# A change to a kernel

A Trainium2 kernel in Tile. Each change is traced through the code before it is run; then its result is given, and at the end why.

## The inputs

From the reference program:

~~~python
D_MODEL = 2048
BATCH = 1
SEQ = 256
DEPTH = 1
MLA_HEADS = 16
MLA_Q_RANK = 512
MLA_KV_RANK = 512
MLA_NOPE = 128
MLA_ROPE = 64
MLA_V = 128
MLA_QK_DIM = MLA_NOPE + MLA_ROPE
ROPE_THETA = 10000.0
FOX_HEADS = 16
FOX_HEAD_DIM = 128
FOX_FORGET_BIAS = 2.0
MLA_WIDTH = MLA_HEADS * MLA_V
FOX_WIDTH = FOX_HEADS * FOX_HEAD_DIM
MIX_WIDTH = MLA_WIDTH + FOX_WIDTH
Q_BLOCK = 128
PEER_HEADS = 8
PEER_QUERY_DIM = 256
PEER_HALF = PEER_QUERY_DIM // 2
PEER_N_KEYS = 128
PEER_N_EXPERTS = PEER_N_KEYS * PEER_N_KEYS
PEER_TOPK = 16
PEER_BLOCK = 128
NORM_EPS = 1e-6
IN_SPLIT_SIZES = (MLA_Q_RANK, MLA_KV_RANK, MLA_ROPE,
                  FOX_WIDTH, FOX_WIDTH, FOX_WIDTH, FOX_HEADS,
                  MLA_WIDTH, FOX_WIDTH)
IN_WIDTH = sum(IN_SPLIT_SIZES)
IN_SPLIT_POINTS = tuple(sum(IN_SPLIT_SIZES[:i + 1]) for i in range(len(IN_SPLIT_SIZES) - 1))
DEPTH_2 = 2
D_MIX = D_MODEL
A_HEADS = 4
A_HEAD_DIM = 128
A_QK_HALF = A_HEAD_DIM // 2
D_A = A_HEADS * A_HEAD_DIM
def setup_inputs(seed=0):
    out = dict(first_inputs(seed))
    for name, value in second_inputs(seed + 1).items():
        if name != "x":
            out[name + "_2"] = value
    return out
def setup_inputs(seed=0):
    import zlib
    import numpy as np
    out = dict(_drawn_inputs(seed))
    spreads = {}
    factors = {'mix_norm_g': 3.51,
     'b_gate': 6.904,
     'mla_q_latent_g': 7.251,
     'mla_kv_latent_g': 6.288,
     'mla_q_norm_g': 7.778,
     'mla_k_norm_g': 7.678,
     'fox_q_norm_g': 5.106,
     'fox_k_norm_g': 5.751,
     'diff_lambda_2': 6.771,
     'diff_head_gain_2': 30.409,
     'conv_b_2': 8.0,
     'conv_ln_g_2': 31.742,
     'conv_ln_b_2': 28.775}
    for name, (base, spread) in spreads.items():
        noise = np.random.default_rng([zlib.crc32(name.encode()), seed]).standard_normal(out[name].shape)
        drawn = base * np.exp(spread * noise) if base else spread * noise
        out[name] = __import__('jax').numpy.asarray(drawn.astype(out[name].dtype))
    for name, factor in factors.items():
        out[name] = (out[name] * factor).astype(out[name].dtype)
    return out
~~~

## The kernel

This version passes the check below. Parts that the changes do not touch are left out, as marked.

~~~python
import math
from contextlib import ExitStack
import numpy as np
import concourse.bass as bass
import concourse.tile as tile
from concourse import mybir
from concourse._compat import with_exitstack
F32 = mybir.dt.float32
F32R = mybir.dt.float32r
BF16 = mybir.dt.bfloat16
I32 = mybir.dt.int32
U32 = mybir.dt.uint32
AF = mybir.ActivationFunctionType
OP = mybir.AluOpType
AX = mybir.AxisListType
P, T, D, TB = 128, 256, 2048, 2
# ... lines 17 to 30 left out
class Task:
    def __init__(self, gen, after, at, apart, lane):
        self.gen, self.after, self.apart, self.lane = gen, [a for a in after if a is not None], apart, lane
        self.due = self.end = at + apart
        self.done = self.started = False
class Tasks:
    def __init__(self, apart, most):
        self.queue, self.apart, self.most, self.tick = [], apart, most, 0
        self.gap, self.free = [0, 0, 0, 0], [0, 0, 0, 0]
    def add(self, gen, after=(), apart=None, lane=0):
        t = Task(gen, list(after), self.tick, self.apart if apart is None else apart, lane)
        self.queue.append(t)
        return t
    def ready(self, t):
        return all(a.done and self.tick >= a.end for a in t.after) and self.tick >= t.due
    def step(self):
        self.tick += 1
        for lane in range(4):
            if self.tick < self.free[lane]:
                continue
            running = sum(t.started for t in self.queue if t.lane == lane)
            for t in self.queue:
                if t.lane != lane or (not t.started and running >= self.most) or not self.ready(t):
                    continue
                t.started = True
                self.free[lane] = max(self.free[lane], self.tick - 1) + self.gap[lane]
                wait = next(t.gen, END)
                if wait is END:
                    t.done, t.end = True, self.tick + t.apart
                    self.queue.remove(t)
                else:
                    t.due = max(t.due, self.tick - 1) + (t.apart if wait is None else wait)
                break
    def flush(self, tasks):
        for t in tasks:
            while not t.done:
                self.step()
# ... lines 68 to 82 stand in the diff
    sidep = ctx.enter_context(tc.tile_pool(name="sidep", bufs=4, space=bass.MemoryType.PSUM))
    dram = ctx.enter_context(tc.tile_pool(name="dram", bufs=1, space=bass.MemoryType.DRAM))
    ctx.enter_context(tc.manual_schedule())
    count = [0]
    def nm(s):
        count[0] += 1
        return f"{s}_{count[0]}"
    def s4(shape, dt=F32):
        return s4p.tile([P] + shape, dt, tag="s4", name=nm("s4"))
    def s2(shape, dt=F32):
        return s2p.tile([P] + shape, dt, tag="s2", name=nm("s2"))
    def small(n):
        t = smp.tile([P, 32], F32, tag="sm", name=nm("sm"))
        return t[:, 0:n]
    def kept(shape, dt=F32, name="kept", p=P):
        if name in SHARED:
            return const.tile([p] + shape, dt, name=nm(name), tag=SHARED[name], bufs=2)
# ... lines 100 to 106 left out
    X = res.tile([P, TB, D], F32, name="X")
    ident = kept([128], name="ident")
    A.dma_start(out=ident, in_=a["cst"][:, 0:128])
    warm = s2([512], BF16)
    V.memset(warm, 0.0)
    A.activation(out=small(1), in_=warm[:, 0:1], func=AF.Square)
# ... lines 113 to 117 left out
    A.dma_start(out=vec[:, 0:VEC["cb"]], in_=a["vec"][:, 0:VEC["cb"]])
# ... lines 119 to 121 left out
        A.dma_start(out=causal[:, c0:c0 + 128], in_=a["cst"][:, 128:256])
    halves = kept([2], name="halves")
    V.tensor_reduce(out=halves, in_=ident.rearrange("p (a b) -> p a b", a=2), axis=AX.X, op=OP.add)
    def vcol(name, i=0):
        return vec[:, VEC[name] + i:VEC[name] + i + 1]
    def copy_scaled(dst, src, scale):
        A.activation(out=dst, in_=src, func=AF.Copy, scale=scale)
    def rsqrt(src, n, scale, eps, post=1.0, between=()):
        between = list(between)
        v, y, b = small(n), small(n), small(n)
        V.tensor_scalar(out=v, in0=src, scalar1=scale, scalar2=eps, op0=OP.mult, op1=OP.add)
# ... lines 133 to 142 left out
        if post != 1.0:
            V.tensor_scalar(out=y, in0=y, scalar1=post, scalar2=None, op0=OP.mult)
        return y
    def split(hi, lo, src):
        A.copy(out=hi, in_=src)
        V.tensor_tensor(out=lo, in0=src, in1=hi.bitcast(F32), op=OP.subtract)
    def split_scaled(hi, lo, src, scale):
        A.activation(out=hi, in_=src, func=AF.Copy, scale=scale)
        V.scalar_tensor_tensor(out=lo, in0=src, scalar=scale, in1=hi.bitcast(F32), op0=OP.mult, op1=OP.subtract)
    def split_rows(hi, lo, src, gain, k):
        for i in range(2):
            A.activation(out=hi[:, i, :], in_=src[:, i, :], func=AF.Copy, scale=vcol(gain, k + i))
# ... lines 155 to 157 left out
    def transposed(src_of, n):
        for c in range(0, n, 2):
            pt = side()
            pv = pt.rearrange("p (c t) -> p c t", c=2)
            for i in range(min(2, n - c)):
                for tb in range(TB):
                    PE.transpose(pv[:, i, tb * P:(tb + 1) * P], src_of(c + i, tb), ident)
            yield pv, c
    XT = {}
    def new_xt():
        XT["h"] = res.tile([P, 16, T], F32R, tag="xh", name=nm("xh"))
        XT["l"] = res.tile([P, 16, T], F32R, tag="xl", name=nm("xl"))
    def xt_chunk(kg, gain):
        xh, xl = XT["h"], XT["l"]
        for pv, c in transposed(lambda c, tb: X[:, tb, (kg * 4 + c) * P:(kg * 4 + c + 1) * P], 4):
            k = kg * 4 + c
            if gain is None:
                split(xh[:, k:k + 2, :], xl[:, k:k + 2, :], pv)
            else:
                split_rows(xh[:, k:k + 2, :], xl[:, k:k + 2, :], pv, gain, k)
    tasks = Tasks(4, 4)
    jobs = []
    def passes(ps, lh, ll, kc, wh, wl, start, stop, tbs, low=None):
        for tb in tbs:
            t = slice(tb * P, (tb + 1) * P)
            if low is not True:
                PE.matmul(ps[tb], lhsT=lh[:, kc, t], rhs=wh, start=start, stop=False)
                PE.matmul(ps[tb], lhsT=lh[:, kc, t], rhs=wl, start=False, stop=False)
            if low is not False:
                PE.matmul(ps[tb], lhsT=ll[:, kc, t], rhs=wh, start=False, stop=stop)
    def block_jobs(srcs, post, get=None, pre=None, need=None, mid=None, first_by_token=False, by_token=False,
# ... lines 189 to 191 left out
        for kg, src in enumerate(srcs):
            def mm(c, wh, wl, tbs, low=None, kg=kg):
                lh, ll = own(kg) if own else get() if get else (XT["h"], XT["l"])
                if kg == 0 and c == 0 and tbs[0] == 0 and not low:
                    st["ps"] = [acc(), acc()]
                kc = kg * 4 + c
                passes(st["ps"], lh, ll, c if own else kc, wh, wl, kc == 0, kc == 4 * n - 1, tbs, low)
            def at_end(*tb):
                post(st["ps"], *tb)
            jobs.append(Job(src, mm, pre=(lambda *tb, kg=kg: pre(kg, *tb)) if pre else None,
                            post=at_end if kg == n - 1 else None, need=need if kg == 0 else None,
                            mid=(lambda kg=kg: mid(kg)) if mid else None,
                            by_token=by_token or (first_by_token and kg == 0)))
    def add_jobs(srcs, get, need, first=None, after=None, last_by_token=False):
        for n, src in enumerate(srcs):
            def post(ps, *tbs, n=n):
                c = slice(n * 512, (n + 1) * 512)
                for tb in tbs or range(TB):
                    if first is None:
                        V.tensor_tensor(out=X[:, tb, c], in0=X[:, tb, c], in1=ps[tb], op=OP.add)
                    else:
                        V.scalar_tensor_tensor(out=X[:, tb, c], in0=X[:, tb, c], scalar=first, in1=ps[tb],
                                               op0=OP.mult, op1=OP.add)
                if after:
                    after(n, *tbs)
            block_jobs([src], post, get=get, need=need, by_token=last_by_token and n == len(srcs) - 1)
    S = {}
# ... lines 219 to 225 left out
    def start_sums(kg):
        junk = s2([512])
        for tb in range(TB):
            A.activation(out=junk, in_=X[:, tb, kg * 512:(kg + 1) * 512], func=AF.Square,
                         accum_out=S["xss"][:, 4 * tb + kg:4 * tb + kg + 1])
    def start_norm():
        rx = kept([TB], name="rx")
        tot = small(2)
        V.tensor_reduce(out=tot, in_=S["xss"].rearrange("p (b i) -> p b i", b=TB), axis=AX.X, op=OP.add)
# ... lines 235 to 238 left out
    def latent_post(name, gain):
        def post(ps):
            raw = s4([TB, 512])
            sq = s4([TB, 512])
            ss = small(2)
            for tb in range(TB):
                copy_scaled(raw[:, tb], ps[tb], rx(tb))
                A.activation(out=sq[:, tb], in_=ps[tb], func=AF.Square, scale=rx(tb), accum_out=ss[:, tb:tb + 1])
            r = kept([TB], name="rl")
            V.tensor_copy(out=r, in_=rsqrt(ss, 2, 1.0 / 512, 1e-6))
            S[name + "_r"] = r
            h, l = s4([4, T], F32R), s4([4, T], F32R)
            S[name] = (h, l)
            def work():
                for pv, c in transposed(lambda c, tb: raw[:, tb, c * P:(c + 1) * P], 4):
                    split_rows(h[:, c:c + 2, :], l[:, c:c + 2, :], pv, gain, c)
                yield END
            S[name + "_t"] = tasks.add(work())
        return post
    def rope_tables():
        posi = kept([TB], I32, "posi")
        G.dma_start(out=posi, in_=a["pos"])
        fr = s2([32])
        G.dma_start(out=fr, in_=row_bcast(a["freq"], 0, 32))
        gains = s2([2, 64])
        G.dma_start(out=gains.rearrange("p a b -> p (a b)"), in_=row_bcast(a["ropeg"], 0, 128))
# ... lines 265 to 280 left out
        A.activation(out=c, in_=r, func=AF.Sin, scale=0.5)
        A.activation(out=r, in_=r, func=AF.Sin)
# ... lines 283 to 304 left out
    def small_job():
        st = {}
        def mm(part, wh, wl, tbs):
            if part == 0:
                st["ps"] = acc()[0:80, 0:T]
            ps = st["ps"]
            for c in range(4):
                kc = part * 4 + c
                h, l = wh[:, c * 80:(c + 1) * 80], wl[:, c * 80:(c + 1) * 80]
                PE.matmul(ps, lhsT=h, rhs=XT["h"][:, kc, :], start=kc == 0, stop=False)
                PE.matmul(ps, lhsT=h, rhs=XT["l"][:, kc, :], start=False, stop=False)
                PE.matmul(ps, lhsT=l, rhs=XT["h"][:, kc, :], start=False, stop=kc == 15)
        def post():
            kT = s2([T])
            A.copy(out=kT[0:80, :], in_=st["ps"])
            kp = kept([TB, 80], name="kp")
            def work():
                pt = side()
                for tb in range(TB):
                    PE.transpose(pt[:, tb * 80:(tb + 1) * 80], kT[0:80, tb * P:(tb + 1) * P], ident[0:80, 0:80])
                for tb in range(TB):
                    copy_scaled(kp[:, tb], pt[:, tb * 80:(tb + 1) * 80], rx(tb))
                yield END
            t = tasks.add(work())
            S["key_t"] = tasks.add(key_work(kp), [S["rope_t"], t])
            S["forget_t"] = tasks.add(forget_work(kp), [t])
        jobs.append(Job(a["wsm"], mm, post=post, cols=1280))
    def key_work(kp):
# ... lines 333 to 335 left out
        V.tensor_reduce(out=ssk, in_=sq, axis=AX.X, op=OP.add)
# ... lines 337 to 340 left out
    def forget_work(kp):
        bf = s2([16])
        G.dma_start(out=bf, in_=row_bcast(a["bforget"], 0, 16))
        tri = s4([TB, T])
        G.dma_start(out=tri.rearrange("p b t -> p (b t)"), in_=a["cst"][:, 256:768])
        z, u, lf = s2([TB, 16]), s2([TB, 16]), s2([TB, 16])
        S["fd"] = dram.tile([16, T], F32, name="fd")
        yield
        V.tensor_tensor(out=z, in0=kp[:, :, 64:80], in1=bf[:, None, :].to_broadcast([P, TB, 16]), op=OP.add)
        A.activation(out=u, in_=z, func=AF.Abs)
        A.activation(out=u, in_=u, func=AF.Exp, scale=-1.0)
        A.activation(out=u, in_=u, func=AF.Ln, bias=1.0)
        V.scalar_tensor_tensor(out=lf, in0=z, scalar=0.0, in1=u, op0=OP.min, op1=OP.subtract)
        yield
        pf = side()[0:16, 0:T]
        for tb in range(TB):
            PE.matmul(pf, lhsT=lf[:, tb], rhs=tri[:, tb, :], start=tb == 0, stop=tb == TB - 1)
        F = s2([T])
        A.activation(out=F[0:16], in_=pf, func=AF.Copy, scale=-1.0)
        G.dma_start(out=S["fd"], in_=F[0:16])
        yield END
    def forget_bias(g):
        f, f0 = s4([4, T]), s2([4, P])
        G.dma_start(out=f.rearrange("p h t -> p (h t)"), in_=row_bcast(S["fd"], 4 * g * T, 4 * T))
# ... lines 365 to 367 left out
        V.tensor_tensor(out=f[:, :, P:T], in0=f[:, :, P:T], in1=mask, op=OP.add)
        S["fbias", g] = (f0, f)
        yield END
    def raw_of(ps, scales=None):
        raw = s4([TB, 512])
        for tb in range(TB):
            if scales is None:
# ... lines 375 to 378 left out
    def head_sums(raw, nh, w):
        sq = s4([TB, nh, w])
        rv = raw.rearrange("p b (h d) -> p b h d", h=nh)
        A.activation(out=sq, in_=rv, func=AF.Square)
        ss = small(TB * nh)
        V.tensor_reduce(out=ss, in_=sq.rearrange("p b h d -> p (b h) d"), axis=AX.X, op=OP.add)
        return ss
    def scale_heads(raw, r, nh, w):
        rv = raw.rearrange("p b (h d) -> p b h d", h=nh)
        V.tensor_tensor(out=rv, in0=rv,
                        in1=r.rearrange("p (b h) -> p b h", b=TB)[:, :, :, None].to_broadcast([P, TB, nh, w]),
                        op=OP.mult)
    def exchange(src):
        gt = s4([TB, 4, 4, 32])
        mem = dram.tile([P, TB, 4, P], F32, name=nm("xm"))
        for tb in range(TB):
            V.transpose(out=gt[:, tb].rearrange("p q b c -> p b q c"), in_=src[:, tb])
        G.dma_start(out=mem, in_=gt.rearrange("p t q b c -> p t q (b c)"))
# ... lines 397 to 403 stand in the diff
    def to_heads(raw, *gains):
        back = yield from exchange(raw)
        dsts = [s4([4, T]) for _ in gains]
        for dst, gain in zip(dsts, gains):
            copy_scaled(by_32(dst), back, gain)
        return dsts if len(dsts) > 1 else dsts[0]
    def fox_norm(key, raw, gain, post):
        def work():
            ss = head_sums(raw, 4, P)
            yield
            r = rsqrt(ss, 8, 1.0 / P, 1e-6, post)
            scale_heads(raw, r, 4, P)
            yield
            S[key] = yield from to_heads(raw, gain)
            yield END
        return work()
    def softmax_block(sc, b0, b1, sums):
        pr = s2([384])
        mx, nmax = small(2), small(2)
        parts = ((slice(0, 128), b0), (slice(128, 384), b1))
        for i, (c, bias) in enumerate(parts):
            V.tensor_tensor_reduce(out=pr[:, c], in0=sc[:, c], in1=bias, scale=1.0, scalar=-3.0e38, op0=OP.add,
                                   op1=OP.max, accum_out=mx[:, i:i + 1])
        V.tensor_scalar(out=nmax, in0=mx, scalar1=-1.0, scalar2=None, op0=OP.mult)
        for i, (c, bias) in enumerate(parts):
# ... lines 429 to 445 left out
    def attention(parts, b0, b1, v, y, h):
        sc = side()
        qk(sc, parts)
# ... lines 449 to 455 left out
        for tb in range(TB):
# ... lines 457 to 459 left out
    def qk(sc, parts):
        for q0, k1, o0 in ((0, P, 0), (P, T, P)):
            for i, (q, k) in enumerate(parts):
                PE.matmul(sc[:, o0:o0 + k1], lhsT=q[:, q0:q0 + P], rhs=k[:, 0:k1], start=i == 0,
                          stop=i == len(parts) - 1)
    def fox_group(g):
# ... lines 466 to 473 left out
        def post_v(ps):
            v = raw_of(ps, rx)
            y = s4([TB, 512])
            S["yf", g] = y
            S["yf_t", g] = []
            def head(h):
                qT, kT = S["fq", g], S["fk", g]
                f0, f = S["fbias", g]
                yield from attention([(qT[:, h], kT[:, h])], f0[:, h], f[:, h], v, y, h)
# ... lines 483 to 488 left out
    def rope_q_jobs():
        ssr = kept([TB, 16], name="ssr")
        for b in range(2):
            def post(ps, b=b):
                r = S["cq_r"]
                raw = raw_of(ps, lambda tb: r[:, tb:tb + 1])
                def work():
                    sq = s4([TB, 8, 64])
                    rv = raw.rearrange("p b (h d) -> p b h d", h=8)
                    A.activation(out=sq, in_=rv, func=AF.Square)
                    V.tensor_reduce(out=ssr[:, :, 8 * b:8 * b + 8], in_=sq, axis=AX.X, op=OP.add)
                    yield
                    dst = s4([TB, 8, 64])
                    rotate(dst, rv, 0, 8)
                    S["qrot", b] = dst
                    S["ssr"] = ssr
                    yield END
                S["qrot_t", b] = tasks.add(work(), [S["rope_t"]])
            block_jobs([a["wqr"][b]], post, get=lambda: S["cq"], need=lambda: [S["cq_t"]])
    def mla_group(g):
        keys = {}
        def rope_T(src, apart):
            dst = s4([2, 2, T]) if apart else s2([2, T])
            sv = src.rearrange("p b h d -> p b (h d)")
            for pv, c in transposed(lambda c, tb: sv[:, tb, c * P:(c + 1) * P], 2):
                if not apart:
                    A.copy(out=dst, in_=pv)
                for i in range(2 if apart else 0):
                    copy_scaled(dst[:, :, i], pv, halves[:, i:i + 1])
            return dst
        def post_q(ps):
            r = S["cq_r"]
            raw = raw_of(ps, lambda tb: r[:, tb:tb + 1])
            def work():
                ss = head_sums(raw, 4, P)
                yield
                ssv = ss.rearrange("p (b h) -> p b h", b=TB)
                V.tensor_tensor(out=ssv, in0=ssv, in1=S["ssr"][:, :, 4 * g:4 * g + 4], op=OP.add)
                r = rsqrt(ss, 8, 1.0 / 192, 1e-6, 192 ** -0.5)
                scale_heads(raw, r, 4, P)
                qr = s2([TB, 4, 64])
                V.tensor_tensor(out=qr, in0=S["qrot", g // 2][:, :, 4 * (g % 2):4 * (g % 2) + 4, :],
                                in1=r.rearrange("p (b h) -> p b h", b=TB)[:, :, :, None].to_broadcast([P, TB, 4, 64]),
                                op=OP.mult)
                yield 9
                qr = rope_T(qr, False)
                S["mq", g] = ((yield from to_heads(raw, vcol("mq"))), qr)
                yield END
            keys["q"] = tasks.add(work(), [S["qrot_t", g // 2]])
        def post_k(ps):
            r = S["ckv_r"]
            raw = raw_of(ps, lambda tb: r[:, tb:tb + 1])
            def work():
                ss = head_sums(raw, 4, P)
                yield
                ssv = ss.rearrange("p (b h) -> p b h", b=TB)
                V.tensor_tensor(out=ssv, in0=ssv, in1=S["ssk"][:, :, None].to_broadcast([P, TB, 4]), op=OP.add)
                r = rsqrt(ss, 8, 1.0 / 192, 1e-6)
                scale_heads(raw, r, 4, P)
                kr = s2([TB, 4, 64])
                V.tensor_tensor(out=kr, in0=S["kr"].to_broadcast([P, TB, 4, 64]),
                                in1=r.rearrange("p (b h) -> p b h", b=TB)[:, :, :, None].to_broadcast([P, TB, 4, 64]),
                                op=OP.mult)
                yield 9
                kr = rope_T(kr, True)
                S["mk", g] = ((yield from to_heads(raw, vcol("mk"))), kr)
                yield END
            keys["k"] = tasks.add(work(), [S["key_t"]])
        def post_v(ps):
            r = S["ckv_r"]
            v = raw_of(ps, lambda tb: r[:, tb:tb + 1])
            y = s4([TB, 512])
            S["ym", g] = y
            S["ym_t", g] = []
            def head(h):
                (qT, qr), (kT, kr) = S["mq", g], S["mk", g]
                parts = [(qT[:, h], kT[:, h]), (qr[:, h // 2], kr[:, h // 2, h % 2])]
                yield from attention(parts, causal[:, 0:128], causal[:, 128:384], v, y, h)
            for h in range(4):
                S["ym_t", g].append(tasks.add(head(h), [keys["q"], keys["k"]]))
        block_jobs([a["wqn"][g]], post_q, get=lambda: S["cq"], need=lambda: [S["cq_t"]])
# ... lines 570 to 586 stand in the diff
        def pre(kg):
            if kg == 0:
                st["b"] = s2([512])
                G.dma_start(out=st["b"], in_=row_bcast(a["bgate"], (b - 14) * 512, 512))
        def post(ps):
            z = s4([TB, 512])
            for tb in range(TB):
                V.scalar_tensor_tensor(out=z[:, tb], in0=ps[tb], scalar=rx(tb), in1=st["b"], op0=OP.mult, op1=OP.add)
            A.activation(out=z, in_=z, func=AF.Tanh, scale=0.5)
            tasks.flush(S["y" + kind + "_t", g])
            y = S["y" + kind, g]
            V.scalar_tensor_tensor(out=z, in0=z, scalar=1.0, in1=y, op0=OP.add, op1=OP.mult)
            merged_task(("m" + kind, g), z)
        block_jobs([a["win"][b, k] for k in range(4)], post, pre=pre)
    def out_jobs(kind, g, after=None):
        key = ("m" + kind, g)
        kg = g + (4 if kind == "f" else 0)
        add_jobs([a["wout"][kg, n] for n in range(4)], lambda: S[key], lambda: [S[key + ("t",)]], after=after)
# ... lines 605 to 631 left out
    jobs[-4].pre = lambda: S.update(clear_t=tasks.add(clear_tables(), apart=8, lane=1))
# ... lines 633 to 639 left out
    def ffn_chunk(n):
# ... lines 641 to 645 left out
        for tb in range(TB):
            A.activation(out=sq, in_=X[:, tb, n * 512:(n + 1) * 512], func=AF.Square,
                         accum_out=S["fss"][:, tb, n:n + 1])
        def work():
            xt_chunk(n, "ffn")
            if n == 3:
                rf = kept([TB], name="rf")
                tot = small(TB)
                V.tensor_reduce(out=tot, in_=S["fss"], axis=AX.X, op=OP.add)
                V.tensor_copy(out=rf, in_=rsqrt(tot, 2, 1.0 / D, 1e-6))
                S["rf"] = rf
            yield END
        S["chunk_t"][n] = tasks.add(work(), apart=3, lane=1)
# ... lines 659 to 664 left out
    def keys_load():
        kk = [s4([8, 128]) for _ in range(2)]
        for i in range(2):
            G.dma_start(out=kk[i].rearrange("p a b -> p (a b)"), in_=a["keys"][:, i * 1024:(i + 1) * 1024])
# ... lines 669 to 676 left out
    def peer_q_jobs():
# ... lines 678 to 682 left out
        for b in range(4):
            def post(ps, b=b):
                raw = raw_of(ps, rf)
                sc = s4([TB, 4, 128])
                def work():
                    qT = s4([4, T])
                    for pv, c in transposed(lambda c, tb: raw[:, tb, c * P:(c + 1) * P], 4):
                        A.copy(out=qT[:, c:c + 2, :], in_=pv)
                    yield
                    kk = S["keys"][b // 2]
                    for tb in range(TB):
                        pt = side()
                        for c in range(4):
                            PE.matmul(pt[:, c * P:(c + 1) * P], lhsT=qT[:, c, tb * P:(tb + 1) * P],
                                      rhs=kk[:, 4 * (b % 2) + c, :], start=True, stop=True)
                        A.copy(out=sc[:, tb], in_=pt.rearrange("p (c n) -> p c n", c=4))
                    yield END
                t = tasks.add(work(), apart=3)
# ... lines 701 to 720 left out
            block_jobs([a["wpq"][b, k] for k in range(4)], post, pre=peer_pace if b == 0 else None)
    def route(tb, b):
# ... lines 723 to 731 left out
        A.activation(out=gate, in_=gate, func=AF.Exp)
# ... lines 733 to 736 left out
        V.tensor_reduce(out=sm, in_=gate, axis=AX.X, op=OP.add)
        V.reciprocal(out=rs, in_=sm)
        V.tensor_tensor(out=gate, in0=gate, in1=rs[:, :, None].to_broadcast([P, 2, 16]), op=OP.mult)
        for i in range(2):
# ... lines 741 to 744 left out
            V.tensor_reduce(out=ie[:, i], in_=eq, axis=AX.X, op=OP.add)
            yield
        V.scalar_tensor_tensor(out=abf[:, 0], in0=ie[:, 0], scalar=32.0,
                               in1=S["lane"][:, None, :].to_broadcast([P, 2, 16]), op0=OP.mult, op1=OP.add)
# ... lines 749 to 756 left out
    def scatter(b):
        for h in (2 * b, 2 * b + 1):
            for k in range(8):
                for q, gd in enumerate(S["gd"]):
                    pick = S["pick"][q // 2][:, q % 2]
                    G.indirect_dma_start(
# ... lines 763 to 767 left out
    def clear_tables():
        S["gd"] = [dram.tile([P, 2, P * 32], F32, name=f"gd{q}") for q in range(T // QT)]
# ... lines 770 to 775 left out
    def expert_in_jobs(g):
        def post(ps):
            ga = s4([TB, 512])
            for tb in range(TB):
                A.activation(out=ga[:, tb], in_=ps[tb], func=AF.Gelu, scale=rf(tb))
            gt = s4([TB, 4, 4, 32])
            S["ad", g] = dram.tile([P, TB, 4, P], F32, name=f"ad{g}")
            def work():
                for tb in range(TB):
                    V.transpose(out=gt[:, tb].rearrange("p q b c -> p b q c"), in_=ga[:, tb])
                    yield
                G.dma_start(out=S["ad", g], in_=gt.rearrange("p t q b c -> p t q (b c)"))
                yield END
            tasks.add(work(), (), 1)
        block_jobs([a["ut"][g, k] for k in range(4)], post)
    def weights_load(g):
        tasks.flush(S["gates_t"])
        aT, gg = s4([TB, 4, 4 * 32]), s4([T // QT, 2, 4 * 32])
        for q in range(4):
            G.dma_start(out=aT[32 * q:32 * q + 32],
                        in_=S["ad", g][:, :, q].rearrange("(i r) t x -> r t i x", i=4))
        for q, gd in enumerate(S["gd"]):
            G.dma_start(out=gg[:, q], in_=gd[:, :, g * 4 * 32:(g + 1) * 4 * 32])
        S["loaded", g] = (aT, gg)
    def weigh(g):
        def work():
            aT, gg = S["loaded", g]
            h, l = s4([4, T], F32R), s4([4, T], F32R)
            av = aT.rearrange("p t i x -> p (t i x)")
            V.tensor_tensor(out=av, in0=av, in1=gg.rearrange("p q i x -> p (q i x)"), op=OP.mult)
            hv, lv = (x.rearrange("p b (g c) -> p g b c", c=32) for x in (h, l))
            split(hv, lv, aT.rearrange("p t i (b c) -> p (t i) b c", b=4))
            S["W", g] = (h, l)
            yield END
        S["W_t", g] = tasks.add(work(), (), 1, 1)
    def expert_out_jobs(pair, after=None):
        gs = (2 * pair, 2 * pair + 1)
        n0 = len(jobs)
        for n in range(4):
            def post(ps, n=n):
                c = slice(n * 512, (n + 1) * 512)
                for tb in range(TB):
                    V.tensor_tensor(out=X[:, tb, c], in0=X[:, tb, c], in1=ps[tb], op=OP.add)
                if after:
                    after(n)
# ... lines 821 to 837 left out
    def peer_start():
        iota, lane = kept([16], name="iota"), kept([16], name="lane")
# ... lines 840 to 850 left out
    def x_chunk(n):
# ... lines 852 to 854 left out
        def work():
            xt_chunk(n, None)
            yield END
        S["chunk_t"][n] = tasks.add(work(), apart=3, lane=1)
    for pair in range(16):
        expert_out_jobs(pair, after=x_chunk if pair == 15 else None)
    def bias_tables():
        oh, ohr = s2([384]), s2([384], F32R)
        G.dma_start(out=oh[0:96], in_=a["oh"])
        rb = s2([12])
        V.memset(rb[0:96], 0.0)
        G.dma_start(out=rb[0:32], in_=a["relb"])
        G.dma_start(out=rb[32:36], in_=a["kind"])
        G.dma_start(out=rb[64:96], in_=a["relb"])
# ... lines 869 to 871 left out
        A.copy(out=ohr[0:96], in_=oh[0:96])
        A.copy(out=rbr, in_=rb[0:96])
        V.tensor_tensor(out=rbr[64:96], in0=rb[64:96], in1=rbr[64:96].bitcast(F32), op=OP.subtract)
        yield
        for h0 in range(0, 12, 2):
# ... lines 877 to 882 left out
            G.dma_start(out=bass.AP(tensor=scr.tensor, offset=scr.offset + h0 * P * 384,
# ... lines 884 to 886 left out
        for i in range(3):
            bt = s4([4, T])
            G.dma_start(out=bt, in_=bass.AP(tensor=scr.tensor, offset=scr.offset + 4 * i * P * 384 + 127,
                                            ap=[[383, P], [P * 384, 4], [1, T]]))
            S["bias"].append(bt)
        yield END
    def lambdas():
        dl = s2([2, 4, 64])
        G.dma_start(out=dl.rearrange("p a b c -> p (a b c)"), in_=row_bcast(a["dlam"], 0, 512))
# ... lines 896 to 900 left out
        V.tensor_reduce(out=e, in_=pr.rearrange("p l i d -> p (l i) d"), axis=AX.X, op=OP.add)
        A.activation(out=e, in_=e, func=AF.Exp)
# ... lines 903 to 918 left out
    def layer(ly):
        w = a["w2"]
        L = {}
        def heads_post(name, *gains):
            def post(ps):
                raw = raw_of(ps)
                def work():
                    L[name] = yield from to_heads(raw, *gains)
                    yield END
                L[name + "_t"] = tasks.add(work(), apart=11)
            return post
        def silu_gate(ps, y, key, scale, tag):
            th = s4([TB, 512])
            for tb in range(TB):
                A.activation(out=th[:, tb], in_=ps[tb], func=AF.Tanh, scale=0.5)
# ... lines 934 to 936 left out
            merged_task((key, ly), th, scale)
        def diff_post(ps):
            v = raw_of(ps)
            y = s4([TB, 512])
            L["ya"] = y
            ts = []
            def head(h):
# ... lines 944 to 953 left out
                V.tensor_scalar(out=rs[1], in0=rs[1], scalar1=S["lam"][:, ly:ly + 1], scalar2=None, op0=OP.mult)
# ... lines 955 to 974 left out
        def dil_post(b):
            def post(ps):
                v = raw_of(ps)
                y = s4([TB, 512])
                L["yb", b] = y
                L[f"b{b}_t"] = []
                def head(h):
                    q, k = L[f"bq{b}"], L[f"bk{b}"]
                    sc = side()
                    qk(sc, [(q[:, h], k[:, h])])
                    sums, r = small(2), small(2)
                    pr = softmax_block(sc, *head_bias(4 + 4 * b + h), sums)
                    V.reciprocal(out=r, in_=sums)
                    yield 7
                    pts = weights_transposed(pr)
                    yield 7
                    o = values(pts, v, h)
                    for tb in range(TB):
                        V.tensor_scalar(out=y[:, tb, h * P:(h + 1) * P], in0=o[:, tb * P:(tb + 1) * P],
                                        scalar1=r[:, tb:tb + 1], scalar2=0.5, op0=OP.mult, op1=OP.mult)
                    yield END
                for h in range(4):
                    L[f"b{b}_t"].append(tasks.add(head(h), [L[f"bq{b}_t"], L[f"bk{b}_t"], S["bias_t"]]))
            return post
        def conv_u(ps):
            L["cu"] = raw_of(ps)
        def conv_glu(ps):
            u = L["cu"]
            th = s4([TB, 512])
            for tb in range(TB):
                A.activation(out=th[:, tb], in_=ps[tb], func=AF.Tanh, scale=0.5)
            V.scalar_tensor_tensor(out=u, in0=th, scalar=1.0, in1=u, op0=OP.add, op1=OP.mult)
            pads = [s4([2, 288]) for _ in range(2)]
            for pad in pads:
                V.memset(pad[:, :, 0:30], 0.0)
            def work():
                for pv, c in transposed(lambda c, tb: u[:, tb, c * P:(c + 1) * P], 4):
                    A.activation(out=pads[c // 2][:, :, 30:286], in_=pv, func=AF.Copy, scale=0.5)
                yield
                cv = s4([4, T])
                for c in range(4):
                    pad = pads[c // 2][:, c % 2]
                    def tapw(k):
                        return vcol("dw", (ly * 4 + c) * 31 + k)
                    V.tensor_scalar(out=cv[:, c], in0=pad[:, 0:T], scalar1=tapw(0),
                                    scalar2=vcol("cb", ly * 4 + c), op0=OP.mult, op1=OP.add)
                    for k in range(1, 31):
                        V.scalar_tensor_tensor(out=cv[:, c], in0=pad[:, k:k + T], scalar=tapw(k), in1=cv[:, c],
# ... lines 1023 to 1026 left out
                hn = s4([TB, 512])
# ... lines 1028 to 1042 left out
                h, l = s4([4, T], F32R), s4([4, T], F32R)
                for pv, c in transposed(lambda c, tb: hn[:, tb, c * P:(c + 1) * P], 4):
                    z, th = s2([2, T]), s2([2, T])
                    for i in range(2):
                        j = ly * 4 + c + i
                        V.tensor_scalar(out=z[:, i], in0=pv[:, i], scalar1=vcol("cg", j), scalar2=vcol("cbeta", j),
                                        op0=OP.mult, op1=OP.add)
                    A.activation(out=th, in_=z, func=AF.Tanh, scale=0.5)
                    V.scalar_tensor_tensor(out=th, in0=th, scalar=1.0, in1=z, op0=OP.add, op1=OP.mult)
                    A.activation(out=h[:, c:c + 2], in_=th, func=AF.Copy, scale=0.5)
# ... lines 1053 to 1056 left out
            L["conv_t"] = tasks.add(work(), lane=2)
# ... lines 1058 to 1060 left out
        def pre_first(kg, *tb):
            if ly == 0:
# ... lines 1063 to 1069 left out
        def blk(i, post, pre=None, first_by_token=False):
            block_jobs([w[ly, i, k] for k in range(4)], post, pre=pre, first_by_token=first_by_token)
        blk(12, conv_u, pre_first, ly > 0)
# ... lines 1073 to 1082 left out
        blk(3, lambda ps: silu_gate(ps, lambda: L["ya"], "oa", S["hg"][:, ly:ly + 1], "a"))
        blk(10, lambda ps: silu_gate(ps, lambda: L["yb", 0], "ob0", None, "b0"))
        block_jobs([a["pw"][ly]], pw_post, get=lambda: L["cT"], need=lambda: [L["conv_t"]])
        blk(14, lambda ps: silu_gate(ps, lambda: L["yc"], "oc", None, "c"))
        def outs(kg, key, first=None, after=None):
            add_jobs([a["wo2"][ly, kg, n] for n in range(4)], lambda: S[key, ly], lambda: [S[key, ly, "t"]],
                     first=first, after=after, last_by_token=after is not None)
        outs(0, "oa", first=ALPHA)
        blk(11, lambda ps: silu_gate(ps, lambda: L["yb", 1], "ob1", None, "b1"))
        outs(1, "ob0")
        outs(3, "oc")
        def stats(n, *tbs):
            if n == 0:
                S["lst"] = kept([TB, 4, 6], name="lst")
                S["ln"] = kept([TB, 2], name="mv")
                A.activation(out=small(1), in_=vec[:, 0:1], func=AF.Sqrt)
                for c in range(4):
                    gb = S["gb", c] = s4([2, 512])
                    for i, src in enumerate((a["lng"], a["lnb"])):
# ... lines 1102 to 1112 stand in the diff
        xc = X[:, tb, cols(n)]
        V.scalar_tensor_tensor(out=xc, in0=xc, scalar=S["ln"][:, tb, 0:1], in1=S["gb", n][:, 0], op0=OP.subtract,
                               op1=OP.mult)
# ... lines 1116 to 1125 stand in the diff
        V.tensor_scalar(out=h, in0=v, scalar1=-0.5, scalar2=None, op0=OP.mult)
        yield
        A.activation(out=y, in_=v, func=AF.Sqrt)
        yield
        V.reciprocal(out=y, in_=y)
        V.scalar_tensor_tensor(out=h, in0=h, scalar=y, in1=y, op0=OP.mult, op1=OP.mult)
        V.scalar_tensor_tensor(out=y, in0=h, scalar=1.5, in1=y, op0=OP.add, op1=OP.mult)
        S["lnr", tb] = y
        yield
    def xt_block(tb):
        pt = side()
        pv = pt.rearrange("p (c t) -> p c t", c=4)
        for c in range(4):
            PE.transpose(pv[:, c, :], X[:, tb, c * P:(c + 1) * P], ident)
        h, l = (XT[k][:, 0:4, tb * P:(tb + 1) * P] for k in "hl")
        A.copy(out=h, in_=pv)
        return lambda: V.tensor_tensor(out=l, in0=pv, in1=h.bitcast(F32), op=OP.subtract)
    def norm_first(tb):
        S["rstd"] = rstd(tb)
        next(S["rstd"])
        if tb == 0:
            next(S["rstd"])
            centred(0, 0)
            next(S["rstd"])
            scaled(0, 0)
    def norm_chunk(n):
        for tb in range(TB):
            centred(n, tb)
        for tb in range(TB):
            scaled(n, tb)
    def norm_ahead(kg, tb=None):
        if tb == 0:
# ... lines 1158 to 1160 left out
            next(S["rstd"])
            warm_up(2)
            low()
            centred(0, 1)
            next(S["rstd"])
            scaled(0, 1)
        elif tb == 1:
            xt_block(1)()
            norm_chunk(1)
        else:
            xt_chunk(kg, None)
            if kg < 3:
                norm_chunk(kg + 1)
    def store(n, tb):
        nc.sync.dma_start(out=out[tb * P:(tb + 1) * P, cols(n)], in_=X[:, tb, cols(n)])
    def norm_last(tb):
# ... lines 1177 to 1205 stand in the diff
            n = jobs[i].cols // cuts
            raws[i] = wp.tile([P, 2048], F32, tag="raw", name=nm("raw"), bufs=AHEAD)
            for c in range(0, jobs[i].cols, n):
                nc.sync.dma_start(out=raws[i][:, c:c + n], in_=jobs[i].src[:, c:c + n])
    def convert(piece):
        i, q = divmod(piece, 4)
        if i < len(jobs):
            c = jobs[i].cols // 4
            h = wp.tile([P, 512], F32R, tag="hi", name=nm("hi"), bufs=PIECES + 1)
            l = wp.tile([P, 512], F32R, tag="lo", name=nm("lo"), bufs=PIECES + 1)
            split(h[:, 0:c], l[:, 0:c], raws[i][:, q * c:(q + 1) * c])
            parts[piece] = (h[:, 0:c], l[:, 0:c])
            if q == 3:
                raws.pop(i)
                load(i + AHEAD)
    def load_x(n):
        c = slice(n * 512, (n + 1) * 512)
        nc.sync.dma_start(out=X[:, :, c], in_=a["x"][:, c].rearrange("(b p) d -> p b d", p=P))
    warm_up(6)
    for tb in range(TB):
        nc.sync.dma_start(out=X[:, tb, 0:512], in_=a["x"][tb * P:(tb + 1) * P, 0:512])
    load(0, 4)
    for i in range(1, AHEAD):
        load_x(i)
        load(i)
    A.dma_start(out=vec[:, VEC["cb"]:], in_=a["vec"][:, VEC["cb"]:])
    start(0)
    warm_up(5)
    made = [0]
    def convert_to(n):
        while made[0] < n:
            convert(made[0])
            made[0] += 1
    convert_to(4)
# ... lines 1240 to 1245 stand in the diff
            for tb in range(TB):
                if job.pre:
                    job.pre(tb)
                for low in (False, True):
                    for q in range(4):
                        if tb > 0 and low and job.pre:
                            convert_to(4 * i + q + PIECES + 1)
                        job.mm(q, *parts[4 * i + q], (tb,), low)
                    tasks.step()
                if job.post:
                    job.post(tb)
            for q in range(4):
                parts.pop(4 * i + q)
            continue
        if job.pre:
            job.pre()
        for q in range(4):
            if i > 0 or q > 1:
                convert_to(4 * i + q + PIECES + 1)
            job.mm(q, *parts.pop(4 * i + q), range(TB))
            if q == 1 and job.mid:
                job.mid()
            if q == 3 and job.post:
                job.post()
# ... lines 1270 to 1277 left out
def _columns(v):
    v = np.asarray(v)
    return np.ascontiguousarray(v.reshape(-1, P).T)
def _constants():
# ... lines 1282 to 1285 left out
    t = np.arange(T)
    for tb in range(TB):
        cst[:, 256 + tb * T:256 + (tb + 1) * T] = (tb * P + i)[:, None] <= t[None, :]
# ... lines 1289 to 1307 left out
def _layout(inputs):
    i = {k: np.asarray(v) for k, v in inputs.items()}
    arr = {}
    arr["x"] = i["x"].reshape(T, D)
    arr["pos"] = i["positions"].reshape(TB, P).T
# ... lines 1313 to 1325 left out
    arr["ut"] = _tiles(i["peer_u"][0].T)
    arr["pv"] = _rows(i["peer_v"][0])
# ... lines 1328 to 1345 left out
def kernel(**inputs):
    import concourse.bacc as bacc
    from concourse.bass_utils import run_bass_kernel_spmd
# ... lines 1349 to 1352 left out
    out = nc.dram_tensor("out_0_dram", (T, D), F32, kind="ExternalOutput").ap()
# ... lines 1354 to 1356 left out
    return r.results[0]["out_0_dram"].reshape(1, T, D)
~~~

## The check

Each version is built for the chip and then run in the instruction-level simulator with its race detector on. The run must end, and the outputs must be finite and agree with the reference within bounds. A version can fail by a data race, a semaphore race, a deadlock, NaN or inf, wrong values, a read of memory that it has not written, or a refusal by the build. The simulator fills memory that was never written with NaN and refuses most reads of bytes that still belong to an earlier tile. Tile gives a tile its slot at its first write; tiles of one tag take their slots in the order in which the code first writes them, while other ready work may be reordered; a deadlock over slots is found when the kernel is built.

## Change 1, to the kernel above

~~~diff
--- before.py
+++ after.py
@@ -68,15 +68,15 @@
 class Job:
     def __init__(self, src, mm, pre=None, post=None, need=None, cols=2048, mid=None, by_token=False):
         self.src, self.mm, self.pre, self.post, self.need, self.cols, self.mid = src, mm, pre, post, need, cols, mid
-        self.by_token = by_token
+        self.by_token, self.twin = by_token, False
 @with_exitstack
 def hybrid_block_kernel(ctx: ExitStack, tc: tile.TileContext, a: dict, out: bass.AP):
     nc = tc.nc
     V, A, G, PE = nc.vector, nc.scalar, nc.gpsimd, nc.tensor
     const = ctx.enter_context(tc.tile_pool(name="const", bufs=1))
     res = ctx.enter_context(tc.tile_pool(name="res", bufs=1))
-    wp = ctx.enter_context(tc.tile_pool(name="wp", bufs=4))
-    s4p = ctx.enter_context(tc.tile_pool(name="s4p", bufs=16))
+    wp = ctx.enter_context(tc.tile_pool(name="wp", bufs=3))
+    s4p = ctx.enter_context(tc.tile_pool(name="s4p", bufs=18))
     s2p = ctx.enter_context(tc.tile_pool(name="s2p", bufs=7))
     smp = ctx.enter_context(tc.tile_pool(name="smp", bufs=24))
     accp = ctx.enter_context(tc.tile_pool(name="accp", bufs=4, space=bass.MemoryType.PSUM))
@@ -397,7 +397,7 @@
         back = gt.rearrange("p t i b c -> p t i (b c)")
         for q in range(4):
             G.dma_start(out=back[32 * q:32 * q + 32], in_=mem[:, :, q].rearrange("(i r) t x -> r t i x", i=4))
-        yield 12
+        yield 18
         return back.rearrange("p t i (b c) -> p (t i) b c", b=4)
     def by_32(dst):
         return dst.rearrange("p b (g c) -> p g b c", c=32)
@@ -570,17 +570,16 @@
         block_jobs([a["wkn"][g]], post_k, get=lambda: S["ckv"], need=lambda: [S["ckv_t"]])
         block_jobs([a["wv"][g]], post_v, get=lambda: S["ckv"])
     def merged_task(key, m, scale=None):
+        h, l = s4([4, T], F32R), s4([4, T], F32R)
+        S[key] = (h, l)
         def work():
-            back = yield from exchange(m)
-            h, l = s4([4, T], F32R), s4([4, T], F32R)
-            S[key] = (h, l)
-            if scale is None:
-                split(by_32(h), by_32(l), back)
-            else:
-                for b in range(4):
-                    split_scaled(by_32(h)[:, :, b], by_32(l)[:, :, b], back[:, :, b], scale)
+            for pv, c in transposed(lambda c, tb: m[:, tb, c * P:(c + 1) * P], 4):
+                if scale is None:
+                    split(h[:, c:c + 2, :], l[:, c:c + 2, :], pv)
+                else:
+                    split_scaled(h[:, c:c + 2, :], l[:, c:c + 2, :], pv, scale)
             yield END
-        S[key + ("t",)] = tasks.add(work(), apart=2, lane=1)
+        S[key + ("t",)] = tasks.add(work(), apart=7, lane=1)
     def gate_jobs(kind, g):
         b = 14 + g + (4 if kind == "f" else 0)
         st = {}
@@ -1102,11 +1101,12 @@
                         nc.sync.dma_start(out=gb[:, i], in_=row_bcast(src, ly * D + c * 512, 512))
             for tb in tbs or range(TB):
                 V.bn_stats(out=S["lst"][:, tb, n, :], in_=X[:, tb, n * 512:(n + 1) * 512])
-            if tbs:
+            if n == 3:
                 tb = tbs[0]
                 V.bn_aggr(out=S["ln"][:, tb], in_=S["lst"][:, tb].rearrange("p a b -> p (a b)"))
                 (norm_first if ly == 0 else norm_last)(tb)
         outs(2, "ob1", after=stats)
+        jobs[-2].twin = ly == 1
     def cols(n):
         return slice(n * 512, (n + 1) * 512)
     def centred(n, tb):
@@ -1116,10 +1116,6 @@
     def scaled(n, tb):
         xc = X[:, tb, cols(n)]
         V.scalar_tensor_tensor(out=xc, in0=xc, scalar=S["lnr", tb], in1=S["gb", n][:, 1], op0=OP.mult, op1=OP.add)
-    def scaled_beside(n, tb):
-        xc = X[:, tb, cols(n)]
-        A.activation(out=xc, in_=xc, func=AF.Copy, scale=S["lnr", tb])
-        G.tensor_tensor(out=xc, in0=xc, in1=S["gb", n][:, 1], op=OP.add)
     def rstd(tb):
         v, h, y = small(1), small(1), small(1)
         V.tensor_scalar(out=v, in0=S["ln"][:, tb, 1:2], scalar1=1e-5, scalar2=None, op0=OP.add)
@@ -1177,29 +1173,16 @@
         r = rstd(tb)
         next(r)
         next(r)
-        if tb == 0:
-            centred(0, 0)
-            next(r)
-            scaled_beside(0, 0)
-            for n in (1, 2):
-                centred(n, 0)
-                scaled_beside(n, 0)
-        else:
-            centred(3, 0)
-            next(r)
-            scaled_beside(3, 0)
-            for n in (0, 1):
-                centred(n, 1)
-                scaled_beside(n, 1)
-            for n in (2, 3):
-                centred(n, 1)
-            for n in (2, 3):
-                scaled(n, 1)
-            for b, n in ((0, 0), (0, 1), (0, 2), (0, 3), (1, 0), (1, 2), (1, 1), (1, 3)):
-                store(n, b)
+        centred(0, tb)
+        next(r)
+        for n in range(4):
+            scaled(n, tb)
+            store(n, tb)
+            if n < 3:
+                centred(n + 1, tb)
     layer(0)
     layer(1)
-    AHEAD, PIECES = 4, 7
+    AHEAD, PIECES = 3, 7
     raws, parts = {}, {}
     def load(i, cuts=1):
         if i < len(jobs):
@@ -1240,6 +1223,14 @@
     for i, job in enumerate(jobs):
         if job.need:
             tasks.flush(job.need())
+        if job.twin:
+            convert_to(4 * i + 8)
+            for tb in range(TB):
+                for j in (i, i + 1):
+                    for q in range(4):
+                        jobs[j].mm(q, *parts[4 * j + q], (tb,))
+                    jobs[j].post(tb)
+            break
         if job.by_token:
             if not job.pre:
                 convert_to(4 * i + PIECES + 1)
~~~

### Trace

1. Hunks in order.
- `Job` gains `self.twin = False`.
- `wp` default `bufs` 4 to 3; `s4p` 16 to 18 slots of tag `s4`.
- `exchange`: `yield 12` becomes `yield 18`, task pacing only.
- `merged_task`: `h, l` are created at the call; the DRAM exchange gives way to PE transposes into `sidep` PSUM and `split`/`split_scaled` from PSUM; `apart` 2 to 7.
- `stats`: `if tbs:` becomes `if n == 3:`; `jobs[-2].twin = ly == 1`.
- `scaled_beside` is removed.
- `norm_last`: new order of `centred`, `scaled`, `store` on `X`.
- `AHEAD` 4 to 3: slots of tag `raw`, the prologue loop.
- Main loop: twin branch over jobs `i`, `i + 1`; tags `hi`, `lo`, `accp` banks.

2. SBUF space. An `s4([4, T])` tile is 4 x 256 x 4 = 4096 B per partition, so two more slots add 8192 B. Tag `raw` is `[P, 2048]` F32 = 8192 B with `bufs=AHEAD`, so 4 to 3 frees 8192 B. `hi` and `lo` carry their own `bufs=PIECES + 1` = 8. The net growth in the printed tiles is 0.

3. `AHEAD` in the prologue. The lines are:
`nc.sync.dma_start(out=X[:, tb, 0:512], in_=a["x"][tb * P:(tb + 1) * P, 0:512])` for both `tb`, then
`for i in range(1, AHEAD): load_x(i); load(i)`.
`load_x(n)` writes `X[:, :, n*512:(n+1)*512]`.
With `AHEAD` = 4: i = 1 writes columns 512:1024, i = 2 writes 1024:1536, i = 3 writes 1536:2048. All 2048 columns are loaded.
With `AHEAD` = 3: i = 1 and i = 2 only. Columns 0:1536 are loaded and `load_x(3)` is not issued by this loop.

4. Does another line write `X[:, :, 1536:2048]` before its first read? The diff adds no `load_x` call. In the printed code `load_x` is called only in that loop, and `a["x"]` appears only there and in the first 512-column load. `X = res.tile([P, TB, D], F32, name="X")` has no memset in the printed lines. The other printed writers of `X` are `add_jobs`, `expert_out_jobs`, `centred` and `scaled`, and each reads `X` in place as `in0`. The body of `start` (lines 219 to 225) is left out; in the passing version the loop already covered chunks 1 to 3, which matches `D` = 4 x 512. No printed line supplies chunk 3 after the change.

5. Who reads chunk 3 first? `xt_chunk(kg, gain)` transposes `X[:, tb, (kg * 4 + c) * P:(kg * 4 + c + 1) * P]`. For kg = 0 the columns are 0:512, for kg = 2 they are 1024:1536, and for kg = 3, c = 0 they are 12 x 128 = 1536 to 1664. `start_sums(kg)` reads `in_=X[:, tb, kg * 512:(kg + 1) * 512]`, which for kg = 3 is 1536:2048. The calling lines are left out, but chunk 3 must be reached: `XT` has 16 k-rows, `small_job` runs `kc` to 15, and `start_norm` reduces `xss` with four sums for each `tb`. Both reads belong to the first projection, ahead of any `add_jobs` post. They read 2 x 512 x 4 = 4096 B per partition that nothing has written. This holds on every schedule, since the write is absent from the program. The square-sum then carries NaN into `rx` and all that follows, but the unwritten read comes first.

6. Could the build stop earlier over `raw` slots? Three slots hold raws 0, 1, 2. `convert` at `q == 3` does `raws.pop(i)` and `load(i + AHEAD)`, so raw 3 follows the last split of raw 0, raw 4 that of raw 1. In job i the furthest conversion is `4 * i + 3 + PIECES + 1`, pieces up to 4i + 10, that is raw i + 2. Raw i + 2 was issued when piece 4(i - 1) + 3 was converted, which is earlier. The key is always present and each load waits on splits that precede it in the code.

7. Twin branch: which jobs? `outs(2, "ob1", after=stats)` adds four jobs, n = 0 to 3, so `jobs[-2]` is n = 2, and for `ly == 1` these are the last two jobs of the list. For `ly == 0` the value is False. `convert_to(4 * i + 8)` makes pieces up to 4i + 7. Live pieces are 4i to 4i + 7, eight in number, against 8 slots each of `hi` and `lo`. Piece 4i + 7 takes the slot of 4i - 1, whose matmuls belong to job i - 1 and are already issued. `load(i + AHEAD)` past the end is closed by `if i < len(jobs)`.

8. Twin accumulators. `mm` allocates `st["ps"] = [acc(), acc()]` when `kg == 0 and c == 0 and tbs[0] == 0 and not low`. Trip tb = 0, j = i, q = 0 allocates two tiles; j = i + 1 allocates two more; `accp` has `bufs=4`. The line that creates `st` is left out (189 to 191). With one source `n` = 1, so `start` is at kc = 0 and `stop` at kc = 3, and `low=None` issues all three passes. Each `ps[tb]` is a separate live tile, so one group's `start` does not clear the bits of another. The earlier holders of the four slots are released by posts that stand before in the code, so no cycle forms.

9. `stats` under twin. `post(0)` of job n = 2 adds into `X[:, 0, 1024:1536]` and runs `bn_stats` for tb 0; `if n == 3:` keeps `bn_aggr` off. `post(0)` of job n = 3 has `tbs = (0,)`, and `lst[:, 0, 0..3]` is complete by then: n = 0, 1 wrote both `tb` in normal posts. For `ly == 0`, n = 3 is `by_token` through `last_by_token=after is not None`, so `tbs[0]` exists.

10. `norm_last(tb)`. `rstd` has three yields; two `next(r)`, `centred(0, tb)`, then the third sets `S["lnr", tb]`. n = 0: scale, store, centre 1. n = 2: scale, store, centre 3. n = 3: scale, store. Every chunk is centred once before it is scaled, for both `tb`, giving 8 stores. The later tb = 1 posts touch `X[:, 1]` only. The removed GpSimd add held no wait of its own, since Tile derives them from the accesses.

11. `merged_task`. `pv` is `[P, 2, 256]` from `transposed`, matching `h[:, c:c + 2, :]` for c = 0, 2. In `split`, `V.tensor_tensor` has one PSUM input (`src`) and one SBUF input (`hi.bitcast(F32)`); the Trainium skill, PSUM — Partial Sum Buffer, allows VectorE at most one tensor input from PSUM, which is met. The scalar `S["hg"][:, ly:ly + 1]` is a per-partition pointer, and partitions are the feature within a head as `b` = chunk was before. Readers wait through `need` on `S[key + ("t",)]`. The creation of `h, l` moves earlier while their first write stays in the task; the same pattern stands in `latent_post`, and the slot is taken at the first write. A slot cycle in `s4` cannot be counted from the printed lines; the pool grew by two and `gt` is no longer taken here, so it is possible but not shown.

12. Weighing. Certain on every schedule: `X[:, :, 1536:2048]` is read by `xt_chunk(3, ...)` and `start_sums(3)` with no earlier write, because `range(1, AHEAD)` now ends at 2. Possible only: a slot deadlock in `s4` at build time. NaN in the output would follow the read, not precede it. The forecast is a failure by a read of memory never written, in the first projection.

Verdict before the run: it reads memory that it has not written, or goes out of bounds (chance of passing: 4 in 100).

### Result

The version produced NaN or inf.

~~~text
NonfiniteError: side_73_338 has 32768 nan elements, 100%
~~~

## Trying a fix

Steps 3 to 5 found it: `range(1, AHEAD)` never reaches `load_x(3)`. The 32768 NaN elements of `side_73_338` are 128 x 256, one `src[:, i, :]` read in `split_rows`, likely for chunk 3. The repair must load four chunks whatever `AHEAD` is.

~~~diff
--- before.py
+++ after.py
@@ -1209,7 +1209,8 @@
         nc.sync.dma_start(out=X[:, tb, 0:512], in_=a["x"][tb * P:(tb + 1) * P, 0:512])
     load(0, 4)
-    for i in range(1, AHEAD):
+    for i in range(1, D // 512):
         load_x(i)
-        load(i)
+        if i < AHEAD:
+            load(i)
     A.dma_start(out=vec[:, VEC["cb"]:], in_=a["vec"][:, VEC["cb"]:])
     start(0)
~~~

`D // 512` is 4, so `load_x` again covers columns 512:2048, while `load` still fills only raws 0 to 2; raw 3 comes once, from `convert`. No tile is added, so space and slots stay as in the version that already built and reached the simulator. What remains is a value or race fault behind the NaN, in `merged_task` or the twin branch; steps 7 to 11 speak against one. Chance of passing: 89 in 100.

The patched version passed the check.

The pass confirms that `X[:, :, 1536:2048]` is loaded again and that the rest of the change stands with it in the simulator; the patched version was not run on a chip. The patch cures the fault and takes back no part of the change. That the failing read was the one in `split_rows` for chunk 3 rests on left-out calling lines, as the try's "likely" says; the run does not show it.

## Why change 1 failed

A tile has only what the program writes into it: the number of `load_x` calls is fixed by the width of `X`, four chunks of 512 columns, and not by the weight prefetch depth. Before the change `AHEAD` was 4, equal to that count by coincidence, which protected the loop.

Here the transposes of `xt_chunk` read the unwritten columns of `X` without a refusal, and the NaN went into a `side` tile.

A chip would be harmed too, by the code alone: a quarter of the input columns never reach SBUF, and the projection and residual use leftover bytes (not run).

The trace in hindsight. The cause was found; the predicted form of failure was not the one reported. Steps 3 to 5 decided it. Step 12, "a failure by a read of memory never written", and the verdict are wrong as to the stop: the unwritten read of step 5 does come first, but the read by the transposes of `xt_chunk` was not refused, and the run ended on NaN in a `side` tile. Steps 4, 5 and 8 rested on left-out lines (`start`, the callers, `st`). The `s4` slot deadlock that steps 11 and 12 held possible is settled: both versions built, and the patched version passed with the other changes in place.

To carry over. When a prefetch depth such as `AHEAD` is lowered, check every loop bounded by it for other work, such as input chunk loads, whose count is fixed by the shape. A never-written part of a live tile can show up in the simulator as NaN downstream, as here behind a PE transpose, and not only as a refused read.
